# A change to a kernel

A Trainium2 kernel in raw Bass. Each change is traced through the code before it is run; then its result is given, and at the end why.

## The inputs

From the reference program:

~~~python
D_MODEL = 1024
BATCH = 1
SEQ = 256
DEPTH = 2
HEAD_DIM = 64
H_GDN = (3 * D_MODEL) // (8 * HEAD_DIM)
H_MOBA = D_MODEL // (4 * HEAD_DIM)
H_MLSTM = D_MODEL // HEAD_DIM - H_GDN - H_MOBA
W_GDN = H_GDN * HEAD_DIM
W_MOBA = H_MOBA * HEAD_DIM
W_MLSTM = H_MLSTM * HEAD_DIM
MIX_WIDTH = W_GDN + W_MOBA + W_MLSTM
CONV_WIDTH = 4
GDN_CHUNK = 64
MLSTM_CHUNK = 64
MOBA_BLOCK = 256
MOBA_TOPK = 3
MOBA_Q_BLOCK = 128
D_FF = 2816
N_SUB = 3
ALPHA = (2 * DEPTH) ** 0.25
BETA_INIT = (8 * DEPTH) ** -0.25
ADA_INIT = 0.1
LN_EPS = 1e-5
NORM_EPS = 1e-6
IN_SIZES = [3 * W_GDN, H_GDN, H_GDN, W_GDN,
            3 * W_MOBA,
            2 * W_MLSTM, W_MLSTM, H_MLSTM, H_MLSTM, W_MLSTM]
IN_SPLITS = [int(s) for s in np.cumsum(IN_SIZES)[:-1]]
D_IN = int(sum(IN_SIZES))
GRID_W = 64
CTX_LEN = 256
N_MIXERS = 4
Q_BLOCK = 128
ROPE_BASE = 10000.0
EPS = 1e-6
F32 = jnp.float32
MLA_HEADS = 16
MLA_Q_RANK = 384
MLA_KV_RANK = 256
MLA_NOPE = 64
MLA_ROPE = 32
MLA_V = 64
GLA_HEADS = 4
def setup_inputs(seed=0):
    out = dict(first_inputs(seed))
    for name, value in second_inputs(seed + 1).items():
        if name != "x":
            out[name + "_2"] = value
    return out
def setup_inputs(seed=0):
    import zlib
    import numpy as np
    out = dict(_drawn_inputs(seed))
    spreads = {}
    factors = {'ada_b': 3.015,
     'gdn_norm': 8.0,
     'mlstm_i_bias': 8.0,
     'mlstm_norm': 7.971,
     'ada_b_2': 2.808,
     'norm_g_2': 2.798,
     'mla_q_norm_2': 8.0,
     'mla_w_uq_2': 3.043,
     'mla_kv_norm_2': 8.0,
     'gla_b_gf_2': 7.374,
     'gla_b_gb_2': 8.0,
     'gla_o_norm_2': 5.885}
    for name, (base, spread) in spreads.items():
        noise = np.random.default_rng([zlib.crc32(name.encode()), seed]).standard_normal(out[name].shape)
        drawn = base * np.exp(spread * noise) if base else spread * noise
        out[name] = __import__('jax').numpy.asarray(drawn.astype(out[name].dtype))
    for name, factor in factors.items():
        out[name] = (out[name] * factor).astype(out[name].dtype)
    return out
~~~

## The kernel

This version passes the check below. Parts that the changes do not touch are left out, as marked.

~~~python
from contextlib import ExitStack
import numpy as np
import concourse.bass as bass
from concourse import mybir
ALU = mybir.AluOpType
ACT = mybir.ActivationFunctionType
AX = mybir.AxisListType
F32 = mybir.dt.float32
F32R = mybir.dt.float32r
P = 128
T = 256
D = 1024
# ... lines 13 to 38 left out
FFN_ORDER = [c for p in range(FT // 2 + 1) for c in
             ((("w13", 2 * p), ("w13", 2 * p + 1)) if p < FT // 2 else ()) + ((("w2", p - 1),) if p else ())]
# ... lines 41 to 70 left out
def build(nc, stream, cols_in, tab_in, wg_in, xt_in, ct_in, out, marks):
    found, order = {}, []
    with ExitStack() as ctx:
# ... lines 74 to 104 left out
        PS = ctx.enter_context(nc.psum_tensor("ps", [P, 8, 512], F32))
        tensor_done, scalar_done = sem("tensor_done"), sem("scalar_done")
        vector_done, gpsimd_done = sem("vector_done"), sem("gpsimd_done")
# ... lines 108 to 113 left out
        def step(*key):
            return marks[key][1] if marks else 1
# ... lines 116 to 121 left out
        def bank(b, lo=0, hi=512):
# ... lines 123 to 220 left out
        GATE, SPLIT_MODS = 8, (0, 2, 5)
        MIXER_ADA = {0: 0, 1: 1, 3: 2, 4: 3, 6: 4, 8: 5, 10: 6, 11: 7}
        LATE_MODS = [(6, ch) for ch in range(GATE, 12)] + [(7, ch) for ch in range(GATE)]
        def ada_of(m, p):
            if m != 5:
                return p
            return p - 2 if 2 <= p < GATE + 2 else None
        def beside(s, n=384):
            return bank(0, 0, n) if s % 2 == 0 else bank(7, 128, 128 + n)
        def late_ada(m, p):
            return GATE + p // 2 if m in SPLIT_MODS and p % 2 and p < 8 else None
        def is_late(m, ch):
            return m in SPLIT_MODS and ch >= GATE
        def by_rows(m, ch):
            return m == 0 and ch < GATE
        def by_gpsimd(m, ch):
            return [0] if m in (2, 5) and ch < GATE else []
        def mod_acc(m, ch):
            if m == 7 or m == 6 and ch >= GATE:
                return tiles(W(12800 + 1024 * (ch % 4), 1024), 256)
            if m == 6:
                return tiles(W(6144, 1024), 256)
            if is_late(m, ch):
                return tiles(W(7168, 512), 256)
            return tiles(W(6144 + 512 * (ch % 2), 512), 256)
        def mod_before(m, ch):
            if is_late(m, ch):
                return (m, ch - 1) if ch > GATE else None
            if (m, ch) in LATE_MODS:
                i = LATE_MODS.index((m, ch))
                return LATE_MODS[i - 4] if i >= 4 else None
            if m == 7:
                return None
            back = {6: 1}.get(m, 2)
            return (m, ch - back) if ch >= back else None
        def in_slot(m, ch):
            return m in (2, 5) and ch < GATE
        def mod_sum(m, ch, i):
            if in_slot(m, ch):
                return ring[:, found["chunk_no", "ada", m, ch][1] % RING, 0:256]
            return mod_acc(m, ch)[:, 2 * i]
        def mod_prod(m, ch):
            return ring[:, found["chunk_no", "ada", m, ch][1] % RING, :]
        block = ctx.enter_context(nc.Block())
        @block.tensor
        def _(eng):
            done = Steps(tensor_done, found)
            last = [None]
            held = [None]
            def mm(o, l, r, start, stop, free=False):
                last[0] = nc.tensor.matmul(o, l, r, start=start, stop=stop, skip_group_check=free)
            def turn(o, i, k=128):
                last[0] = nc.tensor.transpose(o, i, ident[0:k, 0:k])
            def row_tile(parity):
                if parity:
                    last[0].then_inc(tensor_done, 1)
                    done.named()
                    eng.wait_ge(tensor_done, done.count)
            def take(*tag):
                held[0] = n = len(order)
                found[("chunk_no",) + tag] = ("", n)
                order.append(tag)
                eng.wait_ge(landed[n % RING], loads(n))
                return ring[:, n % RING, :]
            def take_both(*tag):
                held[0] = n = len(order)
                found[("chunk_no",) + tag] = ("", n)
                order.append(tag)
                order.append(("rounded",))
                return n
            def release():
                last[0].then_inc(tensor_done, 1)
                done.named("chunk", held[0])
                if held[0] + 1 < len(order) and order[held[0] + 1] == ("rounded",):
                    found["chunk", held[0] + 1] = found["chunk", held[0]]
            def leave(*tag):
                found[("chunk_no",) + tag] = ("", len(order))
                order.append(tag)
            def mod_cols(m, ch):
                eng.wait_ge(*step_of("modsum", m, ch))
                n = 1 if m < 6 else 2
                if ch == 0 and m:
                    eng.wait_ge(vector_done, step("mod", m - 1))
                late = 32 if is_late(m, ch) else 0
                for t in range(2):
                    for i in range(n):
                        c = (2 * ch + t) * n + i + late
                        mm(bank(7, c, c + 1), mod_sum(m, ch, i)[:, P * t:P * t + P], ones[:, 0:1], True, True)
                last[0].then_inc(tensor_done, 1)
                done.named("modcol", m, ch)
                if in_slot(m, ch):
                    found["chunk", found["chunk_no", "ada", m, ch][1]] = found["modcol", m, ch]
                if ch == 11:
                    found["modps", m] = found["modcol", m, ch]
# ... lines 315 to 320 stand in the diff
                    eng.wait_ge(vector_done, step("low", m, c))
                    return whi(c), tiles(low[:, n % RING, :], 256)
                for p in range(12):
                    if p < FT // 2:
                        for j in (2 * p, 2 * p + 1):
                            hi, lo = take_halves("w13", l, f, j)
                            b = 4 + j % 3
                            if j >= 3:
                                eng.wait_ge(vector_done, step("h", m, j - 3))
                            if j == 0:
                                for k in range(KT):
                                    eng.wait_ge(scalar_done, step("xh", m, k))
                                    for half in range(2):
                                        mm(bank(b, 256 * half, 256 * half + 256), hi[:, k, P * half:P * half + P], xhi[:, k, :], k == 0 and half == 0, False, free=True)
                                for k in range(KT):
                                    for half in range(2):
                                        mm(bank(b, 256 * half, 256 * half + 256), lo[:, k, P * half:P * half + P], xhi[:, k, :], False, False, free=True)
                                for k in range(KT):
                                    eng.wait_ge(vector_done, step("xl", m, k))
                                    for half in range(2):
                                        mm(bank(b, 256 * half, 256 * half + 256), hi[:, k, P * half:P * half + P], xlo[:, k, :], False, k == KT - 1, free=True)
                            else:
                                for half in range(2):
                                    o, at = bank(b, 256 * half, 256 * half + 256), slice(P * half, P * half + P)
                                    for k in range(KT):
                                        mm(o, hi[:, k, at], xhi[:, k, :], k == 0, False)
                                        mm(o, lo[:, k, at], xhi[:, k, :], False, False)
                                        mm(o, hi[:, k, at], xlo[:, k, :], False, k == KT - 1)
                            release()
                            found["ab", m, j] = found["chunk", held[0]]
                            c += 1
                            if j % 2 == 0 and late_ada(m, p):
                                leave("ada", m, late_ada(m, p))
                    if p >= 1:
                        hi, lo = take_halves("w2", l, f, p - 1)
                        def down(i, t):
                            j = 2 * p - 2 + i
                            o = bank(t // 2, 256 * (t % 2), 256 * (t % 2) + 256)
                            k, at = 4 * i + t // 2, slice(P * (t % 2), P * (t % 2) + P)
                            mm(o, hi[:, k, at], hhi[:, j % 4, :], j == 0 and t % 2 == 0, False, free=True)
                            mm(o, lo[:, k, at], hhi[:, j % 4, :], False, False, free=True)
                            mm(o, hi[:, k, at], hlo[:, j % 4, :], False, j == FT - 1, free=True)
                        if p < FT // 2:
                            for i in range(2):
                                eng.wait_ge(vector_done, step("h", m, 2 * p - 2 + i))
                                for t in range(KT):
                                    down(i, t)
                        else:
                            for t in range(KT):
                                for i in range(2):
                                    if t == 0:
                                        eng.wait_ge(vector_done, step("h", m, 2 * p - 2 + i))
                                    down(i, t)
                                if t % 2 and t < KT - 1:
                                    last[0].then_inc(tensor_done, 1)
                                    done.named("accb", m, t // 2)
                        j = 2 * p - 1
                        release()
                        c += 1
                        found["down", m, j] = found["down", m, j - 1] = found["chunk", held[0]]
                    if ada_of(m, p) is not None:
# ... lines 382 to 387 stand in the diff
            def norm_sums(m):
                if m == 5:
                    eng.wait_ge(scalar_done, step("sqc"))
                    for t in range(KT):
                        mm(bank(6, 0, 256), ones, sq_c[:, t], t == 0, t == KT - 1)
                    last[0].then_inc(tensor_done, 1)
                    done.named("ms2c")
                for t in range(KT):
                    eng.wait_ge(vector_done, step("res", m, t))
                    mm(bank(4, 0, 256), ones, tiles(ff_res, 256)[:, t], t == 0, t == KT - 1)
                last[0].then_inc(tensor_done, 1)
                done.named("mu", m)
                if m % 3 != 1 and m != 5:
                    mod_cols(m + 1, 11)
                for t in range(KT):
                    eng.wait_ge(scalar_done, step("sq", m, t // 2))
                    mm(bank(5, 0, 256), ones, tiles(ff_sq, 256)[:, t], t == 0, t == KT - 1)
                last[0].then_inc(tensor_done, 1)
                done.named("var", m)
            def mixer(l):
                m = 3 * l + 1
                at = {"n": 0, "slot": 0}
                def head(ap, h, c=None):
                    a = ap[64 * (h % 2):64 * (h % 2) + 64, h // 2, :]
                    return a if c is None else a[:, P * c:P * c + P]
                def half(o, h):
                    return o[64 * (h % 2):64 * (h % 2) + 64, :]
                def project(o, w, ch, t, first=False):
                    for k in range(KT):
                        if first:
                            eng.wait_ge(*step_of("xmt", m, k))
                        if ch < 13:
                            mm(o, w[:, k, P * t:P * t + P], xa[:, k, XS], k == 0, k == KT - 1)
                        else:
                            mm(o, xa[:, k, T + P * t:T + P * t + P], w[:, k, 0:o.shape[1]], k == 0, k == KT - 1)
                def weights(i, ch):
                    w = tiles(take("win", l, ch), 256)
                    if i in MIXER_ADA:
                        leave("ada", m + 1, MIXER_ADA[i])
                    return w
                held_w = [None, None]
                def part(name):
                    kind, s = name.rstrip("0123456789."), at["slot"]
                    what = name[len(kind):]
                    at["slot"] += 1
                    if s >= 2:
                        eng.wait_ge(*step_of("fread", m, s - 2))
                    if s in MOD_AT:
                        mod_cols(m + 1, MOD_AT[s])
                    elif s - 2 in MOD_AT and MOD_AT[s - 2] == GATE - 1:
                        eng.wait_ge(vector_done, step("mod", m + 1))
                    if kind == "p":
                        ch, t = [int(x) for x in what.split(".")]
                        if t == 0:
                            held_w[:] = [weights(6 + WIN_LATER.index(ch), ch), held[0]]
                        project(beside(s, 256 if ch < 15 else 128), held_w[0], ch, t)
                        if t:
                            held[0] = held_w[1]
                            release()
                            found["beside", m, s] = found["chunk", held[0]]
                            return
                    elif kind == "q":
                        ch, o = int(what), beside(s, 256)
                        w = weights(6 + WIN_LATER.index(ch), ch)
                        for t in range(2):
                            project(o[:, P * t:P * t + P], w, ch, t)
                        release()
                        found["beside", m, s] = found["chunk", held[0]]
                        return
                    elif kind == "ms":
                        h = int(what)
                        o = beside(s)
                        eng.wait_ge(*step_of("fread", m, 3))
                        mm(o[:, 0:P], head(mqk[:, 0:2], h, 0), head(mqk[:, 2:4], h, 0), True, True)
                        mm(o[:, P:384], head(mqk[:, 0:2], h, 1), head(mqk[:, 2:4], h), True, True)
                    elif kind == "mt":
                        h = int(what)
                        o = beside(s)
                        eng.wait_ge(vector_done, step("mp", m, h))
                        for k in range(3):
                            turn(o[:, P * k:P * k + P], m_s[:, h, P * k:P * k + P])
                    elif kind == "mo":
# ... lines 470 to 475 left out
                    elif kind == "lm":
# ... lines 477 to 479 left out
                    elif kind == "lb":
                        h = int(what)
                        mm(beside(s, 256), each(ident[:, ROW_I + h:ROW_I + h + 1], 128)[:, 0, :], r_max, True, True)
                    elif kind == "ls":
# ... lines 484 to 708 left out
            def mla():
# ... lines 710 to 754 left out
                def queries(h):
# ... lines 756 to 761 left out
                    elif h == 1:
# ... lines 763 to 925 left out
                for ch in range(4):
# ... lines 927 to 949 left out
                    leave("ada", 7, GATE + ch)
                    if ch:
                        next_sums(2 * ch - 2)
                        mod_cols(7, GATE + ch - 1)
# ... lines 954 to 1170 left out
            for ch in range(GATE):
# ... lines 1172 to 1181 left out
            mod_cols(0, GATE - 1)
# ... lines 1183 to 1192 left out
        def _(eng):
            eng.dma_start(cols[:, :], cols_in).then_inc(params_in, 16)
            eng.dma_start(tab[:, 0:HEAD], tab_in[:, 0:HEAD]).then_inc(ones_in, 16)
            mid = found["chunk_no", "w13", 1, 1, 4][1]
            wg_after = found["chunk_no", "gla_in", 0][1]
            rows = 0
            for n, tag in enumerate(order):
# ... lines 1200 to 1205 left out
                if n == GATE:
                    eng.dma_start(res[:, :, XS], xt_in.rearrange("(k p) t -> p k t", p=P)).then_inc(tokens_in, 16)
                if n == GATE + 5:
# ... lines 1209 to 1221 left out
        def _(eng):
# ... lines 1223 to 1237 left out
            def whole(m, c):
# ... lines 1239 to 1241 left out
                elif m:
# ... lines 1243 to 1301 left out
            def ffn(l, f):
# ... lines 1303 to 1307 left out
                for c, (kind, j) in enumerate(FFN_ORDER):
                    if kind == "w13":
# ... lines 1310 to 1316 left out
            def mixer(l):
                m = 3 * l + 1
                at = {"n": 0}
                def gate_or_copy(t, src, *key):
                    if t < 12:
                        act(zg[:, t - 9], src, ACT.Silu, *key).then_inc(scalar_done, 1)
                    elif t < 16:
# ... lines 1324 to 1330 left out
                def part(s):
# ... lines 1332 to 1346 left out
                    elif kind == "q":
                        eng.wait_ge(tensor_done, step("beside", m, s))
                        act(vt[:, :, 512:640], tiles(beside(s, 256), P), ACT.Copy, *key).then_inc(scalar_done, 1)
                    elif kind == "ms":
# ... lines 1351 to 1356 left out
                    elif kind == "mt":
# ... lines 1358 to 1361 left out
                    elif kind == "mo":
# ... lines 1363 to 1366 left out
                    elif kind == "lm":
# ... lines 1368 to 1371 left out
                    elif kind == "lb":
# ... lines 1373 to 1629 left out
                high("gla_in", 7)
                gate_out(18, 4)
                high("gla_in", 8)
                gate_out(19, 5)
                eng.wait_ge(scalar_done, raw)
                act(a_gate[:, 0], a_gate[:, 0], ACT.Silu, "gate0").then_inc(scalar_done, 1)
                eng.wait_ge(tensor_done, step("ao"))
                act(a_sq, banks(0, 2048), ACT.Square, "aosq").then_inc(scalar_done, 1)
                gate_out(20, 6)
                high("wout2", 1, 0)
                eng.wait_ge(vector_done, step("aoe"))
                rsqrt(a_rs, "aor")
                gate_out(21, 7)
                for k in range(KT):
                    if k in (4, 6, 7):
                        gate_out({4: 22, 6: 23, 7: 24}[k], 7 if k == 6 else 6)
                    if k == 2:
                        high("wout2", 1, 1)
                    eng.wait_ge(vector_done, step("aod", k))
                    act(xhi[:, k, :], a_y[:, k, :], ACT.Copy, "ayh", k).then_inc(scalar_done, 1)
                for ch in range(2, 4):
                    high("wout2", 1, ch)
                for ch in range(4):
                    eng.wait_ge(vector_done, step("fres", ch))
                    act(ff_sq[:, 512 * ch:512 * ch + 512], ff_res[:, 512 * ch:512 * ch + 512], ACT.Square, "fsq", ch).then_inc(scalar_done, 1)
                eng.wait_ge(vector_done, step("fe"))
                rsqrt(ff_rstd, "frs")
            eng.wait_ge(params_in, 16)
            eng.wait_ge(scalar_done, done.count)
            eng.wait_ge(vector_done, step("c_zero"))
            act(c_cols[:, :, 0], col("c", 0, 8), ACT.Silu).then_inc(scalar_done, 1)
            act(sc[:, 0:8], col("c", 0, 8), ACT.Silu).then_inc(scalar_done, 1)
            eng.wait_ge(scalar_done, done.count)
            act(sc[:, 8:24], col("c2", 0, 16), ACT.Silu, "sc").then_inc(scalar_done, 1)
            for l in range(DEPTH):
                ffn(l, 0)
                mixer(l)
                ffn(l, 1)
            mla()
            gla()
        @block.vector
        def _(eng):
            done = Steps(vector_done, found)
            v = nc.vector
            def do(ins, *key):
                done.named(*key)
                return ins
            def tt(o, a, b, op, *key):
                return do(v.tensor_tensor(o, a, b, op), *key)
            def ts(o, a, s1, op0, s2=None, op1=None, *key):
                return do(v.tensor_scalar(o, a, s1, None, op0) if op1 is None else v.tensor_scalar(o, a, s1, s2, op0, op1), *key)
            def stt(o, a, s, b, op0, op1, *key):
                return do(v.scalar_tensor_tensor(out=o, in0=a, scalar=s, in1=b, op0=op0, op1=op1), *key)
            def copy(o, a, *key):
                return do(v.tensor_copy(o, a), *key)
            MUL, ADD, SUB = ALU.mult, ALU.add, ALU.subtract
            def mod_part(m, ch):
                vecs = [i for i in range(1 if m < 6 else 2) if i not in by_gpsimd(m, ch)]
                if not vecs:
                    return
                n = found["chunk_no", "ada", m, ch][1]
                w = tiles(ring[:, n % RING, :], 256)
                acc = mod_acc(m, ch)
                if m == 0 and ch == 0:
                    eng.wait_ge(scalar_done, step("sc"))
                if mod_before(m, ch) is not None:
                    eng.wait_ge(tensor_done, step("modcol", *mod_before(m, ch)))
                eng.wait_ge(landed[n % RING], loads(n))
                for k in range(KT):
                    for i in vecs:
                        c = sc[:, k:k + 1] if m < 6 else sc[:, 8 + 2 * k + i:9 + 2 * k + i]
                        a = acc[:, 2 * i + k % 2, :]
                        if k < 2:
                            ts(a, w[:, k, :], c, MUL).then_inc(vector_done, 1)
                        else:
                            eng.wait_ge(vector_done, done.count + 1 - 2 * len(vecs))
                            stt(a, w[:, k, :], c, a, MUL, ADD, *(("modacc", m, ch) if k == KT - 1 and i == vecs[-1] else ())).then_inc(vector_done, 1)
                found["chunk", n] = found["modacc", m, ch]
                pair = acc.rearrange("p (v e) n -> p v e n", e=2)
                eng.wait_ge(vector_done, done.count)
# ... lines 1710 to 1716 stand in the diff
                ts(aux[:, m % 2, 8:16], mod[:, m % 2, 16:24], 1.0, ADD, 0.5, MUL).then_inc(vector_done, 1)
            def late_gate(m):
                eng.wait_ge(tensor_done, step("modcol", 7, GATE - 1 if m == 6 else 11))
                eng.wait_ge(vector_done, done.count)
                tt(tiles(mod[:, m % 2, 32:48], 2), tiles(bank(7, 32, 48), 2), each(col("ada_b2", 24 * (m - 6) + 16, 8), 2), ADD, "gate", m).then_inc(vector_done, 1)
            def modulation(m):
                if m in SPLIT_MODS or m >= 6:
                    eng.wait_ge(tensor_done, step("modcol", m, GATE - 1))
                else:
                    eng.wait_ge(tensor_done, step("modps", m))
                if m >= 2:
                    eng.wait_ge(scalar_done, step("xm_a", m - 2))
                o = mod[:, m % 2, :]
                x = aux[:, m % 2, :]
                if m in SPLIT_MODS:
                    eng.wait_ge(vector_done, done.count)
                    tt(o[:, 0:16], bank(7, 0, 16), col("ada_b", 24 * m, 16), ADD, "mod", m).then_inc(vector_done, 1)
                    eng.wait_ge(vector_done, done.count)
                    ts(x[:, 0:8], o[:, 8:16], 1.0, ADD, None, None, "aux", m).then_inc(vector_done, 1)
                elif m < 6:
                    eng.wait_ge(vector_done, done.count)
                    tt(o[:, 0:24], bank(7, 0, 24), col("ada_b", 24 * m, 24), ADD, "mod", m).then_inc(vector_done, 1)
                    eng.wait_ge(vector_done, done.count)
                    ts(x[:, 0:8], o[:, 8:16], 1.0, ADD).then_inc(vector_done, 1)
                    if m % 3 == 1:
                        eng.wait_ge(vector_done, done.count)
                        ts(x[:, 8:16], o[:, 16:24], 1.0, ADD, None, None, "aux", m).then_inc(vector_done, 1)
                    else:
                        eng.wait_ge(vector_done, done.count)
                        ts(x[:, 8:16], o[:, 16:24], 1.0, ADD, 0.5, MUL, "aux", m).then_inc(vector_done, 1)
                else:
                    eng.wait_ge(vector_done, done.count)
                    tt(tiles(o[:, 0:32], 2), tiles(bank(7, 0, 32), 2), each(col("ada_b2", 24 * (m - 6), 16), 2), ADD, "mod", m).then_inc(vector_done, 1)
                    eng.wait_ge(vector_done, done.count)
                    ts(x[:, 0:16], o[:, 16:32], 1.0, ADD).then_inc(vector_done, 1)
                    eng.wait_ge(vector_done, done.count)
                    tt(tiles(x[:, 0:16], 2), tiles(x[:, 0:16], 2), each(col("norm_g", 8 * (m - 6), 8), 2), MUL, "aux", m).then_inc(vector_done, 1)
            def affine(o, i, scale, bias, kts, *key):
                eng.wait_ge(vector_done, done.count)
                for t in kts:
                    ts(o[:, t], i[:, t], scale[:, t:t + 1], MUL, bias[:, t:t + 1], ADD, *(key if t == kts[-1] else ())).then_inc(vector_done, 1)
                    if key:
                        found["xmt", key[1], t] = (vector_done.name, done.count)
            def lows(m, c):
                n = of_ffn(m // 3, (m % 3) // 2, c)
                eng.wait_ge(scalar_done, step("whole", m, c))
                tt(tiles(low[:, n % RING, :], 256), tiles(ring[:, n % RING, :], 256), whi(c).bitcast(F32), SUB, "low", m, c).then_inc(vector_done, 1)
            def low_tokens(m):
                for t in range(KT):
                    eng.wait_ge(scalar_done, step("xh", m, t))
                    if t == 0:
                        eng.wait_ge(vector_done, done.count)
                    tt(xlo[:, t, :], xa[:, t, XS], xhi[:, t, :].bitcast(F32), SUB, "xl", m, t).then_inc(vector_done, 1)
            def modulate():
                m, x = 0, aux[:, 0, :]
                affine(xa[:, :, XS], res[:, :, XS], x[:, 0:8], mod[:, 0, 0:8], range(KT), "xm_d", m)
                low_tokens(m)
                lows(m, 1)
                lows(m, 2)
            def context(half):
                hs = slice(4 * half, 4 * half + 4)
                eng.wait_ge(scalar_done, step("rsc"))
                tt(tiles(xn2, 512)[:, hs, CS], res[:, hs, CS], over(rs2[:, 0:256], 4), MUL, "xnc", half).then_inc(vector_done, 1)
# ... lines 1780 to 1787 stand in the diff
                    eng.wait_ge(tensor_done, step("accb", m, t // 2))
                    stt(tiles(ff_res, 256)[:, t], bank(t // 2, 256 * (t % 2), 256 * (t % 2) + 256), g[:, t:t + 1],
                        tiles(ff_ax, 256)[:, t], MUL, ADD, "res", m, t).then_inc(vector_done, 1)
                if m == 5:
                    eng.wait_ge(tensor_done, step("ms2c"))
                    ts(rs2[:, 0:256], bank(6, 0, 256), 1.0 / D, MUL, EPS, ADD, "ms2ce").then_inc(vector_done, 1)
                eng.wait_ge(tensor_done, step("mu", m))
                eng.wait_ge(vector_done, done.count)
                cen = tiles(ff_cen, 256)
                for q in range(4):
                    hs = slice(2 * q, 2 * q + 2)
                    stt(cen[:, hs], over(bank(4, 0, 256), 2), -1.0 / D, tiles(ff_res, 256)[:, hs], MUL, ADD, "cen", m, q).then_inc(vector_done, 1)
                if m % 3 != 1:
                    modulation(m + 1)
                if m == 5:
                    context(0)
                if m < 5:
                    co = aux[:, (m + 1) % 2, :]
                    eng.wait_ge(vector_done, done.count)
                    tt(co[:, 16:24], col("ln_g", 8 * m, 8), co[:, 0:8], MUL).then_inc(vector_done, 1)
                    tt(co[:, 24:32], col("ln_b", 8 * m, 8), co[:, 0:8], MUL).then_inc(vector_done, 1)
                    eng.wait_ge(vector_done, done.count)
                    tt(co[:, 24:32], co[:, 24:32], mod[:, (m + 1) % 2, 0:8], ADD).then_inc(vector_done, 1)
                to_ffn = m < 5 and m % 3
                eng.wait_ge(tensor_done, step("var", m))
                eng.wait_ge(vector_done, done.count)
                ts(ff_rstd, bank(5, 0, 256), 1.0 / D, MUL, LN_EPS, ADD, "ve", m).then_inc(vector_done, 1)
                if to_ffn:
                    lows(m + 1, 0)
                if m == 5:
                    context(1)
                eng.wait_ge(scalar_done, step("rstd", m))
                for q in range(4):
                    hs = slice(2 * q, 2 * q + 2)
                    tt(cen[:, hs], cen[:, hs], over(ff_rstd, 2), MUL, "xn", m, q).then_inc(vector_done, 1)
                if to_ffn:
                    affine(xa[:, :, XS], cen, co[:, 16:24], co[:, 24:32], range(KT), "xm_d", m + 1)
                    low_tokens(m + 1)
                    lows(m + 1, 1)
                    lows(m + 1, 2)
                elif m < 5:
                    affine(xa[:, :, XS], cen, co[:, 16:24], co[:, 24:32], range(4, 8), "xm_d", m + 1)
                else:
                    affine(res[:, :, XS], cen, col("ln_g", 40, 8), col("ln_b", 40, 8), range(4, 8))
                    eng.wait_ge(vector_done, done.count)
                    tt(sq_x[:, 4:8], res[:, 4:8, XS], res[:, 4:8, XS], MUL, "sqx", 1).then_inc(vector_done, 1)
                eng.wait_ge(scalar_done, step("normed", m))
            def ffn(l, f):
                m = 3 * l + 2 * f
                if m == 0:
                    modulate()
                for c, (kind, j) in enumerate(FFN_ORDER):
                    if kind == "w13":
                        eng.wait_ge(scalar_done, step("sil", m, j))
                        eng.wait_ge(vector_done, done.count)
                        tt(ff_h, ff_sil[j % 2], bank(4 + j % 3, 256, 512), MUL, "hf", m, j).then_inc(vector_done, 1)
                        if j >= 4:
                            eng.wait_ge(tensor_done, step("down", m, j - 4))
                        eng.wait_ge(vector_done, done.count)
                        copy(hhi[:, j % 4, :], ff_h).then_inc(vector_done, 1)
                        eng.wait_ge(vector_done, done.count)
# ... lines 1849 to 1854 stand in the diff
                    elif kind == "w13" and late_ada(m, j // 2):
                        mod_part(m, late_ada(m, j // 2))
                if ada_of(m, 11) is not None:
                    mod_part(m + 1, 11)
                norm(m)
            def mixer(l):
                m = 3 * l + 1
                at = {"n": 0}
                def conv(t, src, *key):
                    y = qkv[:, t if t < 9 else t - 7]
                    def cw(tap):
                        return col("gconv", 36 * l + 9 * tap + t) if t < 9 else col("mconv", 24 * l + 6 * tap + t - 16)
                    eng.wait_ge(vector_done, done.count)
                    ts(y, src, cw(3), MUL).then_inc(vector_done, 1)
                    for back in (1, 2):
                        eng.wait_ge(vector_done, done.count)
                        stt(y[:, back:], src[:, :T - back], cw(3 - back), y[:, back:], MUL, ADD).then_inc(vector_done, 1)
                    eng.wait_ge(vector_done, done.count)
                    stt(y[:, 3:], src[:, :T - 3], cw(0), y[:, 3:], MUL, ADD, "conv", m, t).then_inc(vector_done, 1)
                    if key:
                        found[key] = found["conv", m, t]
                def normalise(h):
                    eng.wait_ge(scalar_done, step("mexp", m, h))
                    r = sm8[:, 2 * h:2 * h + 2]
                    do(v.reciprocal(r, r)).then_inc(vector_done, 1)
                    eng.wait_ge(vector_done, done.count)
                    ts(m_s[:, h, 0:P], m_s[:, h, 0:P], r[:, 0:1], MUL).then_inc(vector_done, 1)
                    ts(m_s[:, h, P:384], m_s[:, h, P:384], r[:, 1:2], MUL, None, None, "mp", m, h).then_inc(vector_done, 1)
                def part(s):
                    name = BESIDE[s]
                    kind = name.rstrip("0123456789.")
                    what = name[len(kind):]
                    key = ("fread", m, s)
                    if kind == "p":
                        ch, t = [int(x) for x in what.split(".")]
                        if 8 <= ch < 11:
                            eng.wait_ge(tensor_done, step("beside", m, s))
                            conv(2 * ch + t, beside(s, 256), *key)
                    elif kind == "ms":
                        h = int(what)
                        eng.wait_ge(tensor_done, step("beside", m, s))
                        stt(m_s[:, h], beside(s), QS, table("neg_q", 0, 384), MUL, ADD, *key).then_inc(vector_done, 1)
                        eng.wait_ge(vector_done, done.count)
                        do(v.tensor_reduce(nm8[:, 2 * h:2 * h + 1], m_s[:, h, 0:P], AX.X, ALU.max, negate=True)).then_inc(vector_done, 1)
                        do(v.tensor_reduce(nm8[:, 2 * h + 1:2 * h + 2], m_s[:, h, P:384], AX.X, ALU.max, negate=True), "mneg", m, h).then_inc(vector_done, 1)
                    elif kind == "lb":
                        h = int(what)
                        o = beside(s, 256)
                        eng.wait_ge(tensor_done, step("beside", m, s))
                        tt(l_w[:, h, 0:256], table("neg_t", 0, 256), o, SUB).then_inc(vector_done, 1)
                        tt(l_w[:, h, 256:384], table("neg_t", 256 + P, P), o[:, P:T], SUB, *key).then_inc(vector_done, 1)
                    elif kind == "ls":
                        h = int(what)
                        eng.wait_ge(tensor_done, step("beside", m, s))
                        eng.wait_ge(scalar_done, step("lexp", m, h))
                        stt(l_w[:, h], beside(s), QS, l_w[:, h], MUL, MUL, *key).then_inc(vector_done, 1)
                        found["lp", m, h] = found[key]
                    elif kind == "lx":
                        p = int(what)
                        num, den = bank(0, 0, 256), bank(0, 256, 512)
                        u = slice(256 * p, 256 * p + 256)
                        eng.wait_ge(tensor_done, step("beside", m, s))
                        eng.wait_ge(scalar_done, step("em", m, p))
                        stt(l_em[:, u], den, -1.0, l_em[:, u], MUL, ALU.max).then_inc(vector_done, 1)
                        eng.wait_ge(vector_done, done.count)
                        tt(l_em[:, u], den, l_em[:, u], ALU.max).then_inc(vector_done, 1)
                        eng.wait_ge(vector_done, done.count)
                        do(v.reciprocal(l_em[:, u], l_em[:, u])).then_inc(vector_done, 1)
                        eng.wait_ge(vector_done, done.count)
                        tt(l_h[:, u], num, l_em[:, u], MUL, *key).then_inc(vector_done, 1)
                        eng.wait_ge(vector_done, done.count)
                        tt(l_h[:, u], l_h[:, u], og[:, p], MUL, "lh", m, p).then_inc(vector_done, 1)
                def fill(n):
                    for s in range(at["n"], at["n"] + n):
                        part(s)
                        if BESIDE[s] in AFTER_MS:
                            normalise(AFTER_MS[BESIDE[s]])
                        if s - 1 in MOD_AT and MOD_AT[s - 1] == GATE - 1:
                            eng.wait_ge(*step_of("fread", m, s - 1))
                            modulation(m + 1)
# ... lines 1935 to 2075 left out
            def mla():
# ... lines 2077 to 2170 left out
                for ch in range(4):
                    mod_part(7, GATE + ch)
# ... lines 2173 to 2179 left out
            def gla():
# ... lines 2181 to 2236 left out
                def gather(li):
# ... lines 2238 to 2242 left out
                    elif li < 6:
# ... lines 2244 to 2321 left out
            for ch in range(GATE):
                eng.wait_ge(tensor_done, step("modrow", 0, ch))
                if ch >= 2:
                    eng.wait_ge(tensor_done, step("modcol", 0, ch - 2))
# ... lines 2326 to 2336 left out
        def _(eng):
# ... lines 2338 to 2352 left out
            for m in (2, 5):
                for ch in range(GATE):
# ... lines 2355 to 2367 left out
    both = [first[:, li] + first[:, li].T for li in range(6)]
# ... lines 2369 to 2424 left out
def chunk_of(tag, a):
    kind = tag[0]
# ... lines 2427 to 2430 left out
    if kind == "w13":
# ... lines 2432 to 2500 left out
~~~

## The check

Each version is built for the chip and then run in the instruction-level simulator with its race detector on. The run must end, and the outputs must be finite and agree with the reference within bounds. A version can fail by a data race, a semaphore race, a deadlock, NaN or inf, wrong values, a read of memory that it has not written, or a refusal by the build. The simulator fills memory that was never written with NaN and refuses most reads of bytes that still belong to an earlier tile.

## Change 1, to the kernel above

~~~diff
--- before.py
+++ after.py
@@ -315,6 +315,7 @@
             def ffn(l, f):
                 m = 3 * l + 2 * f
                 c = 0
+                gate_wait = False
                 def take_halves(*tag):
                     n = len(order)
                     take(*tag)
@@ -382,6 +383,11 @@
                         leave("ada", m + 1, ada_of(m, p))
                     if p and late_ada(m, p - 1):
                         mod_cols(m, late_ada(m, p - 1))
+                        if late_ada(m, p - 1) == 11:
+                            gate_wait = True
+                    elif gate_wait:
+                        eng.wait_ge(vector_done, step("gate", m))
+                        gate_wait = False
                     if p and ada_of(m, p - 1) is not None:
                         mod_cols(m + 1, ada_of(m, p - 1))
                 found["acc", m] = found["accb", m, 3] = found["down", m, FT - 1]
@@ -1710,7 +1716,6 @@
                 tt(pair[:, :, 0, :], pair[:, :, 0, :], pair[:, :, 1, :], ADD, "modsum", m, ch).then_inc(vector_done, 1)
             def gate(m):
                 eng.wait_ge(tensor_done, step("modps", m))
-                eng.wait_ge(tensor_done, step("modcol", m + 1, 10 if m < 5 else GATE - 1))
                 eng.wait_ge(vector_done, done.count)
                 tt(mod[:, m % 2, 16:24], bank(7, 48, 56), col("ada_b", 24 * m + 16, 8), ADD, "gate", m).then_inc(vector_done, 1)
                 eng.wait_ge(vector_done, done.count)
@@ -1780,8 +1785,6 @@
             def norm(m):
                 g = aux[:, m % 2, 8:16]
                 eng.wait_ge(tensor_done, step("accb", m, 0))
-                if m in SPLIT_MODS:
-                    gate(m)
                 eng.wait_ge(scalar_done, step("ax", m))
                 eng.wait_ge(vector_done, done.count)
                 for t in range(KT):
@@ -1849,6 +1852,8 @@
                         tt(hlo[:, j % 4, :], ff_h, hhi[:, j % 4, :].bitcast(F32), SUB, "h", m, j).then_inc(vector_done, 1)
                     if c + 3 < len(FFN_ORDER):
                         lows(m, c + 3)
+                    if kind == "w13" and j == 18 and m in SPLIT_MODS:
+                        gate(m)
                     if kind == "w13" and j % 2:
                         if ada_of(m, j // 2) is not None:
                             mod_part(m + 1, ada_of(m, j // 2))
~~~

### Trace

1. The diff, hunk by hunk.
 - Tensor `ffn`: a Python flag `gate_wait = False`.
 - Tensor, end of each `p`: after `mod_cols(m, 11)` the flag is set; at a later `p` an `elif` waits on `vector_done` for `("gate", m)`, before `mod_cols(m + 1, ...)`. Bank 7 is concerned.
 - Vector `gate`: the wait on `modcol` of `m + 1` goes (10, or `GATE - 1` for m = 5).
 - Vector `norm`: the call `gate(m)` goes.
 - Vector `ffn`: `gate(m)` is called at w13 `j == 18` for m in (0, 2, 5), after `lows(m, c + 3)`.

2. The flag by hand. `late_ada(m, p)` gives 8, 9, 10, 11 at p = 1, 3, 5, 7, so `mod_cols(m, late_ada(m, p - 1))` runs at p = 2, 4, 6, 8. At p = 8 the value is 11 and the flag rises. At p = 9 `late_ada(m, 8)` is None, so the `elif` waits and clears the flag. At p = 10 and 11 nothing happens. For m = 3 the flag never rises, so no missing `("gate", 3)` mark is asked for.

3. Is bank 7 written while `gate` reads columns 48:56? The writes are `mod_cols`. For m = 0, p = 8 issues `mod_cols(0, 11)` and then `mod_cols(1, 7)`, and the latter is after the `modps` increment. `modps` alone therefore does not cover it. But before `gate` the vector queue passes `eng.wait_ge(scalar_done, step("sil", m, j))` with j = 18, and then reads bank 4 + 18 % 3 = 4. That product needs `ab` for 18, the increment of `release()` at p = 9, which follows `mod_cols(1, 7)` on PE. The Trainium skill's TensorE page says matmuls start and complete in program order, so these writes have landed. The scalar wait for `ab` itself is left out, but `sil` 18 reads the result of that chunk.

4. The next bank-7 write is `mod_cols(1, 8)` at p = 9. It stands below the new `elif`, whose wait is for `"gate"`, the key on the very `tt` that reads bank 7. The read thus finishes before the write. For m = 2 the chapters are the same with m + 1 = 3. For m = 5, `ada_of(5, 7)` is 5 at p = 8 and `ada_of(5, 8)` is 6 at p = 9: same order. Chunks w13 use banks 4 to 6 and w2 uses 0 to 3, so no other matmul there meets bank 7.

5. Are columns 48:56 right? `late` = 32 and c = 2 * ch + t + 32 gives 48 to 55 for ch 8 to 11. `mod_cols(1, ...)` uses 0 to 23 and `mod_cols(6, ch)` for the ch 0 to 7 issued in this `ffn` at most 31. The values survive, and ch 11 is complete under `modps`.

6. Can the new wait close a cycle? Tensor at the end of p = 9 needs `gate`, which needs vector to pass j = 18 (c = 26) and `lows(m, 29)`. `modsum(m, 11)` comes from `mod_part` at j = 14. `lows(29)` needs the scalar `whole` of w13 20, thus a landed chunk and a free `whi` slot. Tensor releases of 18, 19 and w2 8 all stand before the wait. Between the wait and p = 10 lies only `mod_cols(m + 1, 8)` (6 for m = 5); p = 10 itself waits for low 29 anyway. Does anything up to `gate` need that `modcol`? `mod_part(m + 1, 8)` at j = 17 waits `modcol` 6, done at p = 7; for m = 5 `mod_part(6, 6)` waits ch 5, done at p = 8. Ada ring slots are freed by `modacc`, not by `modcol`, for m + 1 in (1, 3, 6). Lines of `whole` are left out; no printed edge makes a cycle.

7. Earlier writes: `mod[:, m % 2, 16:24]` and `aux[:, m % 2, 8:16]`. Their last users, for m - 2, are earlier vector instructions; `modulation(m)` for a split m touches only 0:16 and 0:8. `norm` still has `eng.wait_ge(vector_done, done.count)` before its `stt` reads `g`.

8. What else did the removed wait guard? `accb` 0 at p = 11 precedes `mod_cols(m + 1, 10)` on PE, so `ff_res` may now be written while that runs. Might `ff_res` overlap `mod_acc`? Its place is left out. The m = 3 sublayer never called `gate`, has the same `mod_acc` places (`6144 + 512 * (ch % 2)`) for m + 1 = 4, and writes `res` under only `accb`, `ax`. That same access pair is already unguarded there. For m = 5, ch 7 runs at p = 10, before `accb`.

9. The `if kind == "w13" and j % 2` chain keeps its `elif`, since the new `if` precedes it. Operands of `gate` are unchanged.

10. Forecast: the riskiest access is the early read of bank 7; `sil` 18 orders it behind the p = 8 columns and `step("gate", m)` holds back the p = 9 ones. No fault was found, so a pass is expected.

Verdict before the run: it passes the check (chance of passing: 88 in 100).

### Result

The version passed the check. It also gave the right result on a Trainium2 chip.

## Why change 1 passed

A near version failed with a data race:

~~~text
PsumBankConflict: PSUM bank conflict (core 0): PE WRITE(ps) and the earlier DVE READ(ps) both use PSUM bank 7, partitions 0-31, and nothing orders them: the earlier instruction is DVE instruction #250 and engine PE is only synchronized with DVE instructions through #245.
Prior Instruction I-14592 : DVE TensorTensor wait:S[vector_done]>=249 out=[dt.float32@mod_set+16:[[96, 128], [1, 8]]] in=[dt.float32@ps_set+3632:[[4096, 128], [1, 8]], dt.float32@cols_set+40:[[485, 128], [1, 8]]] op=AluOpType.add  update:S[vector_done]++1
[cut]
~~~

From that version to this one:

~~~diff
--- before.py
+++ after.py
@@ -316,4 +316,5 @@
                 m = 3 * l + 2 * f
                 c = 0
+                gate_wait = False
                 def take_halves(*tag):
                     n = len(order)
@@ -383,4 +384,9 @@
                     if p and late_ada(m, p - 1):
                         mod_cols(m, late_ada(m, p - 1))
+                        if late_ada(m, p - 1) == 11:
+                            gate_wait = True
+                    elif gate_wait:
+                        eng.wait_ge(vector_done, step("gate", m))
+                        gate_wait = False
                     if p and ada_of(m, p - 1) is not None:
                         mod_cols(m + 1, ada_of(m, p - 1))
@@ -1847,5 +1853,5 @@
                     if c + 3 < len(FFN_ORDER):
                         lows(m, c + 3)
-                    if kind == "w13" and j == 20 and m in SPLIT_MODS:
+                    if kind == "w13" and j == 18 and m in SPLIT_MODS:
                         gate(m)
                     if kind == "w13" and j % 2:
~~~

The fragile spot is the early read in `gate`, `bank(7, 48, 56)`. PE keeps writing the next sublayer's `mod_cols` into other columns of bank 7. The PSUM page of the Trainium skill sets the rule: synchronise by bank × quadrant, not by address.

Earlier writes: `modps` precedes `mod_cols(1, 7)` at p = 8, so it does not cover that write. `step("sil", m, j)` at j = 18 does, because chunk 18 is released at p = 9; the scalar wait itself is left out.

Later writes: at p = 9 `eng.wait_ge(vector_done, step("gate", m))` stands on PE before `mod_cols(m + 1, 8)` (ch 6 for m = 5). The key is carried by the reading `tt` itself.

The near version read at j = 20 with no PE wait. Offset 3632 is 7 × 512 + 48, so DVE #250 is the `gate` read. The message does not print the PE write; it is likely `mod_cols(1, 9)` at p = 10. That write waits for `modsum` 9, made at j = 19, before the gate. Counting back from #250 gives low 32, `h` 20, the copy, `hf`, then low 31 as #245: exactly the last DVE result PE had awaited, for w2 9.

Moving to j = 18 alone would leave `mod_cols(m + 1, 8)` unordered; the added wait closes it (not run separately).

The trace in hindsight. Steps 3 and 4 decided it: `sil` 18 orders the p = 8 writes before the read, and the wait for `"gate"` holds back those of p = 9. Recounted: late columns 48 to 55, c = 26 at j = 18, low 29, and `mod_cols(m, 11)` at p = 8 all hold. Step 3 rested partly on the left-out scalar wait for `ab`, step 6 on the left-out lines of `whole`, and step 8 on the unprinted place of `ff_res`. The run settles the deadlock doubt of step 6, and it reported no race over the wait removed in step 8.

To carry over. When a PSUM read is moved earlier among another engine's writes to the same bank, check both sides: that the earlier writes have completed, and that the next write is ordered after the read, even where the columns are disjoint.
